# A change to a kernel

A Trainium2 kernel in Tile. Each change is traced through the code before it is run; then its result is given, and at the end why.

## The inputs

From the reference program:

~~~python
D_MODEL = 1024
BATCH = 1
SEQ = 2048
DEPTH = 1
EPS = 1e-6
N_HEADS_ATT = 8
N_KV_HEADS = 2
HEAD_DIM_ATT = 64
GROUP_SIZE = N_HEADS_ATT // N_KV_HEADS
WINDOW = 128
BLOCK = 128
N_HEADS_M = 4
HEAD_DIM_M = 128
CHUNK = 128
CONV_WIDTH = 3
ATT_Q = N_HEADS_ATT * HEAD_DIM_ATT
ATT_KV = N_KV_HEADS * HEAD_DIM_ATT
M_W = N_HEADS_M * HEAD_DIM_M
MIX_WIDTH = ATT_Q + M_W
N_GATES = 4 * N_HEADS_M
IN_SIZES = [ATT_Q, ATT_KV, ATT_KV, M_W, M_W, M_W, M_W, N_GATES]
IN_COLS = int(sum(IN_SIZES))
IN_SPLITS = [int(s) for s in np.cumsum(IN_SIZES)[:-1]]
D_FF = ((8 * D_MODEL // 3 + 255) // 256) * 256
N_MOD = 6
kernel_name = "hymba_style_attn_mlstm_encoder_layer"
_drawn_inputs = setup_inputs
def setup_inputs(seed: int = 0) -> dict:
    key = jax.random.key(seed)
    ks = jax.random.split(key, 20)
    nrm = lambda k, shape, scale: jax.random.normal(k, shape, jnp.float32) * scale
    gain = lambda k, shape: 1.0 + 0.02 * jax.random.normal(k, shape, jnp.float32)
    fb = jnp.linspace(3.0, 6.0, N_HEADS_M, dtype=jnp.float32)
    b_gates = jnp.concatenate([
        nrm(ks[8], (DEPTH, N_HEADS_M), 0.1),
        fb + nrm(ks[9], (DEPTH, N_HEADS_M), 0.1),
        nrm(ks[10], (DEPTH, N_HEADS_M), 0.1),
        fb + nrm(ks[11], (DEPTH, N_HEADS_M), 0.1),
    ], axis=-1)
    return {
        "x": nrm(ks[0], (BATCH, SEQ, D_MODEL), 1.0),
        "c": nrm(ks[1], (BATCH, D_MODEL), 1.0),
        "w_mod": nrm(ks[2], (DEPTH, D_MODEL, N_MOD * D_MODEL), D_MODEL ** -0.5),
        "b_mod": nrm(ks[3], (DEPTH, N_MOD * D_MODEL), 0.02),
        "g_norm1": gain(ks[4], (DEPTH, D_MODEL)),
        "w_in": nrm(ks[5], (DEPTH, D_MODEL, IN_COLS), D_MODEL ** -0.5),
        "conv_w": nrm(ks[6], (DEPTH, CONV_WIDTH, 2 * M_W), CONV_WIDTH ** -0.5),
        "conv_b": nrm(ks[7], (DEPTH, 2 * M_W), 0.02),
        "b_gates": b_gates,
        "sink": nrm(ks[12], (DEPTH, N_HEADS_ATT), 0.5),
        "g_attn_out": gain(ks[13], (DEPTH, ATT_Q)),
        "g_mlstm_out": gain(ks[14], (DEPTH, M_W)),
        "w_out": nrm(ks[15], (DEPTH, MIX_WIDTH, D_MODEL), MIX_WIDTH ** -0.5),
        "g_norm2": gain(ks[16], (DEPTH, D_MODEL)),
        "w_ffn_in": nrm(ks[17], (DEPTH, D_MODEL, 2 * D_FF), D_MODEL ** -0.5),
        "w_ffn_out": nrm(ks[18], (DEPTH, D_FF, D_MODEL), D_FF ** -0.5),
        "g_final": gain(ks[19], (D_MODEL,)),
    }
def setup_inputs(seed=0):
    import zlib
    import numpy as np
    out = dict(_drawn_inputs(seed))
    spreads = {}
    factors = {'g_norm1': 6.535,
     'conv_b': 200.0,
     'sink': 8.0,
     'g_attn_out': 63.798,
     'g_mlstm_out': 100.645,
     'g_norm2': 13.715,
     'g_final': 22.283}
    for name, (base, spread) in spreads.items():
        noise = np.random.default_rng([zlib.crc32(name.encode()), seed]).standard_normal(out[name].shape)
        drawn = base * np.exp(spread * noise) if base else spread * noise
        out[name] = __import__('jax').numpy.asarray(drawn.astype(out[name].dtype))
    for name, factor in factors.items():
        out[name] = (out[name] * factor).astype(out[name].dtype)
    return out
~~~

## The kernel

This version passes the check below. Parts that the changes do not touch are left out, as marked.

~~~python
import math
from collections import deque
from contextlib import ExitStack
from functools import partial
from itertools import chain, cycle
import concourse.bass as bass
import concourse.tile as tile
from concourse import mybir
from concourse.masks import make_identity
from concourse._compat import with_exitstack
F32 = mybir.dt.float32
F32R = mybir.dt.float32r
# ... lines 13 to 19 left out
P = 128
T = 2048
D = 1024
KT = D // P
# ... lines 24 to 26 left out
HA, KV, HD = 8, 2, 64
HM = 4
# ... lines 29 to 36 left out
):
# ... lines 38 to 44 left out
    pp = ctx.enter_context(tc.tile_pool(name="psum", bufs=2, space=PSUM))
# ... lines 46 to 51 left out
    vst_d = dp.tile([T, KV, 2, HD], F32, name="vst_d")
    vaug_d = dp.tile([T, HM, 129], F32, name="vaug_d")
    qk_d = dp.tile([2, HM, NB, P, 512], F32, name="qk_d")
    qst_d = dp.tile([HA, P, T], F32, name="qst_d")
    kst_d = dp.tile([KV, 2, P, T], F32, name="kst_d")
    mxa_d = dp.tile([NT, 512, P], F32, name="mxa_d")
    mxm_d = dp.tile([HM, NT, P, P], F32, name="mxm_d")
    og_d = dp.tile([NT, HM, P, P], F32, name="og_d")
    x1_d = dp.tile([T, D], F32, name="x1_d")
    bc_d = dp.tile([HM, NT, 4, P], F32, name="bc_d")
# ... lines 62 to 77 left out
    gml = cp.tile([P, HM], F32, name="gml")
    O_G1, O_BM, O_G2, O_CB, O_CW, O_GA, O_GM, N_A, N_B = 0, 8, 56, 64, 72, 96, 100, 56, 48
    def rsqrt(pl, v, n, d, tag, bufs=2):
# ... lines 81 to 102 left out
        while any(f is g for f in fill):
            pull()
    def split(src, hi, lo):
        act.activation(hi, src, AF.Copy)
        dve.tensor_tensor(lo, src, hi.bitcast(F32), SUB)
    xs, s2s = ExitStack(), ExitStack()
    hp = ctx.enter_context(tc.tile_pool(name="big", bufs=1, side="left"))
    def big(i, name, shape=(P, 2, 512), dt=F32R):
        return hp.tile(list(shape), dt, tag=f"big{i}", name=name)
    class Kt:
        def __init__(self, n, name):
            self.t = [[big(8 * n + 4 * z + i, name) for i in range(4)] for z in range(2)]
# ... lines 115 to 123 left out
    def scaled(xt, r, on_act=False):
        for i, t in enumerate(xt):
            if on_act:
                act.activation(t, t, AF.Copy, scale=r[:, i:i + 1])
            else:
                dve.tensor_scalar(t, t, r[:, i:i + 1], None, MUL)
    def turned(t, xt, k, tag, gs, shift):
# ... lines 131 to 134 left out
    def turn0(k, tag=None):
        ps = bank(tag or "bd"[k % 2], "trn")
        for i in range(4):
            pe.transpose(ps[:, i * P:(i + 1) * P], xts[0][i][:, k * P:(k + 1) * P], ident)
        return ps
    def kept0(k):
        return raw0[k // 2 - 1][:, k % 2]
    def operand0(k, ps, between=None):
        t = s1.tile([P, 512], F32, tag="ntmp", name="ntmp", bufs=2)
        for o in (hT[0](0, k), t):
            act.activation(o, kept0(k) if ps is None else ps, AF.Identity, bias=mod[:, 0, k:k + 1], scale=gs1[:, k:k + 1])
            if between:
                between()
                between = None
        return t
    def operand_low(k, t):
        dve.tensor_tensor(hT[0](1, k), t, hT[0](0, k).bitcast(F32), SUB)
    def turned_split(pl, xt, k, gs, shift, dst):
        t = pl.tile([P, 512], F32, tag="ntmp", name="ntmp", bufs=2)
        turned(t, xt, k, "bd"[k % 2], gs, shift)
# ... lines 155 to 157 left out
    def load_mod(m, z):
        r = []
        for k in range(0, KT, 2):
            w = big(wm_slots[0], "wmod", (P, 2, 512), F32)
# ... lines 162 to 200 left out
    def cols_steps(c0, cut=False):
# ... lines 202 to 209 left out
        act.activation(hi, r, AF.Copy)
# ... lines 211 to 244 left out
            f()
        if dues:
            if i % 3 == 2 and dues[0][0] <= 0:
                sp.dma_start(*dues.popleft()[1:])
            for r in dues:
                r[0] -= 1
    maskb = cp.tile([P, 2, P], F32, name="maskb")
    s1 = xs.enter_context(tc.tile_pool(name="sx", bufs=2, side="left", reuse_waits="tile"))
    with tc.tile_pool(name="sw", bufs=2, side="right", reuse_waits="tile") as sw:
        hand, pre = ExitStack(), ExitStack()
        others = {getattr(mybir.EngineType, e) for e in ("DVE", "Activation", "Pool", "SP")}
        hand.enter_context(tc.manual_schedule(engines={mybir.EngineType.PE}))
        pre.enter_context(tc.manual_schedule(engines=others))
        c8 = s1.tile([8, P], F32, name="c8", bufs=1)
        rows = [s1.tile([n, P], F32, name="rows", bufs=1) for n in (N_A, N_B)]
        sp.dma_start(c8, c.rearrange("o (a b) -> (o a) b", b=P))
        for src, o, n in ((g_norm1, O_G1, 8), (b_mod, O_BM, 48)):
            act.dma_start(rows[0][o:o + n, :], src.rearrange("o (a b) -> (o a) b", b=P))
        def load_x(n):
            r = [None] * 4
            for i in (0, 3, 1, 2) if n == 2 else range(4):
                t = (big(20 + 4 * n + i, "xt", (P, D), F32) if n in (1, 2) else
                     s1.tile([P, D], F32, tag="x4", name="xt", bufs=4))
                sp.dma_start(t, x[(4 * n + i) * P:(4 * n + i + 1) * P, :])
                r[i] = t
            return r
        xts = [load_x(0)]
        wm = {(m, 0): load_mod(m, 0) for m in (1, 0)}
        ps = bank("a", "colps")
        pe.transpose(ps[:, :KT], c8, ident[:KT, :KT])
        cc8 = s1.tile([P, KT], F32, name="cc8", bufs=1)
        th = s1.tile([P, KT], F32, name="th", bufs=1)
        dve.tensor_copy(cc8, ps[:, :KT])
        act.activation(th, cc8, AF.Tanh, scale=0.5)
        dve.scalar_tensor_tensor(sc_col, th, 1.0, cc8, ADD, MUL)
        dve.tensor_scalar(sc_col, sc_col, 0.5, None, MUL)
        sc_row = big(23, "sc_row", (P, KT, P), F32)
        dve.tensor_copy(sc_row, sc_col.unsqueeze(2).to_broadcast([P, KT, P]))
        def columns_of(z, o, n):
            ps = bank("ac"[z], "colps")
            pe.transpose(ps[:, :n], rows[z], ident[:n, :n])
            dve.tensor_copy(cols[:, o:o + n], ps[:, :n])
        columns_of(0, 0, N_A)
        dve.memset(maskb, 0.0)
        pool.affine_select(maskb[:, 0, :], maskb[:, 0, :], pattern=[[1, P]], compare_op=ALU.is_ge,
                           fill=NEG, base=0, channel_multiplier=-1)
        pool.affine_select(maskb[:, 1, :], maskb[:, 1, :], pattern=[[-1, P]], compare_op=ALU.is_ge,
                           fill=NEG, base=0, channel_multiplier=1)
        bg = sw.tile([P, 16], F32, name="bg", bufs=1)
        NA, NV = 272, 384
        wh = sw.tile([P, KT, NA + NV], F32R, name="wnh", bufs=1)
        wl = sw.tile([P, KT, NA + NV], F32R, name="wnl", bufs=1)
        BD = (slice(0, 4), slice(4, 8))
        def scales(z):
            dve.scalar_tensor_tensor(gs1[:, BD[z]], mod[:, 1, BD[z]], 1.0, cols[:, O_G1 + 4 * z:O_G1 + 4 * z + 4], ADD, MUL)
        def load_nat(z):
            w4 = w_in[z * 512:(z + 1) * 512].rearrange("(k p) c -> p k c", p=P)
            r = [big(16 + 4 * z, "wnr", (P, 4, 144), F32)] + [big(17 + 4 * z + i, "wnr", (P, 2, 512), F32) for i in range(2)]
            sp.dma_start(r[0][:, :, 0:128], w4[:, :, C_VA:C_VA + 128])
            sp.dma_start(r[0][:, :, 128:144], w4[:, :, C_G:C_G + 16])
            for i in range(2):
                sp.dma_start(r[1 + i], w4[:, 2 * i:2 * i + 2, C_VM:C_VM + 512])
            return r
        def nat_part(z, i):
# ... lines 309 to 317 stand in the diff
        def square1(ssq, xt, i):
            jk = s1.tile([P, D], BF16, tag="junk", name="junk", bufs=1)
            act.activation(jk, xt[i], AF.Square, accum_out=ssq[:, i:i + 1])
        def norm1(n, xt, ssq=None):
            hT.append(Kt(n, f"hT{n}"))
            r = rsqrt(s1, squares(s1, xt) if ssq is None else ssq, 4, D, "rs")
            yield True
            for i in range(4):
                scaled([xt[i]], r[:, i:i + 1], n == 1 and i == 3)
            yield True
            for k in range(KT):
                turned_split(s1, xt, k, gs1, mod[:, 0, :], hT[n])
                yield True
        wrow = deque(["big16", "big17", "big18", "big20"])
        rows_todo = deque((m, z) for m in (2, 3, 4, 5) for z in range(2))
        rows_open = deque()
        class ModRow:
            def __init__(self):
                self.m, self.z = rows_todo.popleft()
                self.w, self.hl = [], None
            def load(self):
                for k in range(0, KT, 2):
                    w = (hp if "b" in wrow[0] else sw if "m" in wrow[0] else wp).tile([P, 2, 512], F32, tag=wrow[0], name="wmod", bufs=1)
                    wrow.rotate(-1)
                    sp.dma_start(w, w_mod[k * P:(k + 2) * P, self.m * D + self.z * 512:self.m * D + (self.z + 1) * 512]
                                 .rearrange("(k p) c -> p k c", p=P))
                    self.w.append(w)
            def sums(self):
                self.acc = sw.tile([P, 512], F32, tag="macch" if self.m in (3, 4) and self.z else "macc", name="macc", bufs=1)
                if not self.w:
                    self.load()
                for k in range(KT):
                    w = self.w[k // 2][:, k % 2, :]
                    if k == 0:
                        dve.tensor_scalar(self.acc, w, sc_col[:, 0:1], None, MUL)
                    else:
                        dve.scalar_tensor_tensor(self.acc, w, sc_col[:, k:k + 1], self.acc, MUL, ADD)
            def halves(self):
                self.row = (s1 if self.m == 2 else wp).tile([1, 512], F32, tag="mrow" if self.m == 2 else "oth", name="brow", bufs=1)
                sp.dma_start(self.row, b_mod[:, self.m * D + self.z * 512:self.m * D + (self.z + 1) * 512])
                self.hl = [sw.tile([P, 512], F32R, tag=f"macc{i}", name=f"macc{i}", bufs=1) for i in "hl"]
                split(self.acc, *self.hl)
            def out(self):
                m, z = self.m, self.z
                if self.hl:
                    ps = bank("c", "modrow")
                    for i in range(2):
                        pe.matmul(ps, ones_r, self.hl[i], start=i == 0, stop=i == 1)
                    dve.tensor_tensor(self.row, ps[:1, :], self.row, ADD)
                    sp.dma_start(gate_d[m // 5:m // 5 + 1, z * 512:(z + 1) * 512], self.row)
                else:
                    ps = bank("c", "modps")
                    column_sums(ps, self.acc, ones, True, True)
                    mod_bias(m, z, ps)
        def vec(steps):
            for f in steps:
                if f == "L":
                    rows_open.append(ModRow())
                    rows_open[-1].load()
                elif f == "S":
                    if not rows_open or hasattr(rows_open[-1], "acc"):
                        rows_open.append(ModRow())
                    rows_open[-1].sums()
                elif f == "h":
                    rows_open[0].halves()
                else:
                    rows_open.popleft().out()
        def nat_mm(n, i, pa, pv, ks, by_k=False):
            parts = [(o, cs, k) for o, cs in ((pa[:, :NA], slice(0, NA)), (pv[:, :NV], slice(NA, NA + NV))) for k in ks]
            for o, cs, k in sorted(parts, key=lambda t: t[2]) if by_k else parts:
                lh, ll = (hT[n](s, k, slice(i * P, (i + 1) * P)) for s in (0, 1))
                mm3(o, lh, ll, wh[:, k, cs], wl[:, k, cs], k == 0, k == KT - 1)
                yield True
        wn = [load_nat(0)]
        wm[1, 1] = load_mod(1, 1)
        wm[0, 1] = load_mod(0, 1)
        wn.append(load_nat(1))
        xts.append(load_x(1))
        sp.dma_start(bg, b_gates[0].partition_broadcast(P))
        raw0 = [big(28 + i, "raw0", (P, 2, 512), F32) for i in range(3)]
        for src, o, n in ((g_norm2, O_G2, 8), (conv_b, O_CB, 8), (conv_w[0], O_CW, 24), (g_attn_out, O_GA, 4), (g_mlstm_out, O_GM, 4)):
            sp.dma_start(rows[1][o - N_A:o - N_A + n, :], src.rearrange("o (a b) -> (o a) b", b=P))
        hT.append(Kt(0, "hT0"))
        ssq = squares(s1, xts[0])
        r = rsqrt(s1, ssq, 4, D, "rs")
        s10, s00 = ModSum(1, 0, "c"), ModSum(0, 0, "c")
        def warm(n, tag):
            ps = bank(tag, "warm")
            for _ in range(n):
                pe.matmul(ps[:, :P], ones, ones, start=True, stop=True)
        warm(18, "g")
        s10.pe(0, 1, 3, 5)
        s10.dve(2, 4, 6)
        s10.pe(7)
        scaled(xts[0], r, True)
        s10.total()
        s00.dve(0)
        s10.bias()
        s00.pe(1, 3)
        t0, t1 = turn0(0), turn0(1)
# ... lines 418 to 441 stand in the diff
                pe.matmul(o, hT[0](1, k, ts), wh[:, k, cs], start=False, stop=False)
        s11, s01 = ModSum(1, 1, "d"), ModSum(0, 1, "b")
        raw = []
        def keep():
# ... lines 446 to 459 stand in the diff
        s11.bias()
        s01.pe(6, 7)
        ssq1 = s1.tile([P, 4], F32, tag="ssq", name="ssq")
        for i in range(-1, 2):
            nat_hi(1, i)
        for i in range(-1, 1):
            nat_lo(1, i)
        s01.total()
        products_low(3, parts)
        s01.bias()
        scales(1)
        for k in range(4, KT):
            t = operand0(k, None, partial(nat_hi, 1, k - 4) if k > 5 else None)
            if k < 6:
                i = k - 4
                jk = s1.tile([P, D], BF16, tag="junk", name="junk", bufs=1)
                dve.tensor_tensor_reduce(out=jk, in0=xts[1][i], in1=xts[1][i], op0=MUL, op1=ADD, scale=1.0, scalar=0.0,
                                         accum_out=ssq1[:, i:i + 1])
            if k > 4:
                nat_lo(1, k - 4)
            operand_low(k, t)
            if k < 6:
                products0(k)
        xts.append(load_x(2))
        for i in (2, 3):
            square1(ssq1, xts[1], i)
        gn = cp.tile([P, 2, 2, HM, NT], F32, name="gn")
        bgv = bg.rearrange("p (d y h) -> p y d h", d=2, y=2)
        ssqs = {1: ssq1, 2: s1.tile([P, 4], F32, tag="ssq2", name="ssq", bufs=1)}
# ... lines 489 to 495 stand in the diff
                next(nrm)
                if n:
                    next(nrm)
            if n == 1:
                wrow = deque(["big24", "big25", "big26", "big27"])
                columns_of(1, N_A, N_B)
                dve.tensor_scalar(cvw, cols[:, O_CW:O_CW + 24].rearrange("p (j k) -> p j k", j=3), 0.5, None, MUL)
                dve.tensor_scalar(cvb, cols[:, O_CB:O_CB + KT], 0.5, None, MUL)
                dve.tensor_scalar(gml, cols[:, O_GM:O_GM + HM], 0.5, None, MUL)
            if n + 1 == NB:
                w_first = proj_cols(C_KM)
            for i in range(4):
                tt = 4 * n + i
                if tt < 3:
                    pa, pv = ops[i]
                else:
                    pa, pv = bank("g", "pa"), bank("a", "pv")
                ev = EVERY[n][i]
                if tt == 4:
                    vec("L")
                    xts.append(load_x(3))
                if tt == 5:
                    pre.close()
                for j, _ in enumerate(nat_mm(n, i, pa, pv, range(6 if tt < 3 else 0, KT), tt in (0, 4))):
                    if (tt, j) in SQ2:
                        square1(ssqs[2], xts[2], SQ2.index((tt, j)))
                    if (tt, j) == (4, 9):
                        nrm = norm1(2, xts[2], ssqs[2])
                        next(nrm)
                        next(nrm)
                    if ev and j % ev == ev - 1 or tt == 3 and j in (4, 6, 8, 10, 12, 13, 14, 15):
                        next(nrm, None)
                    if j == KT:
                        vec(VECS.get(tt - 0.5, ""))
                if tt == 10:
                    deque(nrm, 0)
                    wrow = deque(["w1h", "w1l", "wm0", "wm1"])
# ... lines 533 to 540 stand in the diff
                dve.tensor_tensor(vs[:, :, 1, :], pav, vs[:, :, 0, :].bitcast(F32), SUB)
                dve.tensor_tensor(gn[:, :, :, :, tt], pa[:, 128:144].rearrange("p (d y h) -> p y d h", d=2, y=2), bgv, ADD)
                act.activation(va[:, 1:, :128], pv[:, :384].rearrange("p (h d) -> p h d", d=128), AF.Copy)
                if tt == 0:
                    next(nrm)
                pool.memset(va[:, :, 128:129], 1.0)
                vec(VECS.get(tt, ""))
                sp.dma_start(vst_d[tt * P:(tt + 1) * P], vs.bitcast(F32))
                sp.dma_start(vaug_d[tt * P:(tt + 1) * P], va)
        assert not rows_open and not rows_todo
        dve.scalar_tensor_tensor(gs2, mod[:, 4, :], 1.0, cols[:, O_G2:O_G2 + KT], ADD, MUL)
    s2 = s2s.enter_context(tc.tile_pool(name="s2", bufs=2, side="right", reuse_waits="tile"))
    rT, wT, eT, dec = (s2.tile([P, P], F32, name=n, bufs=1) for n in ("rT", "wT", "eT", "dec"))
    def proj_mm(ps, w, n):
        for k in range(KT):
            for i in range(3):
                pe.matmul(ps, w[i == 2][:, k, :], hT[n](i == 1, k), start=(k == 0 and i == 0),
                          stop=(k == KT - 1 and i == 2))
                yield True
    def conv_tile(j, h, ws_=None):
        w = cols_take() if ws_ is None else ws_[0]
        kk = j * HM + h
        w0, w1, w2 = (cvw[:, i, kk:kk + 1] for i in range(3))
        edge = s2.tile([P, 2 * NB], F32, tag="edge", name="edge")
        prev = None
        def finish(a, n):
            t = s2.tile([P, 512], F32, tag="ctanh", name="ctanh")
            act.activation(t, a, AF.Tanh)
            def rest():
                dve.scalar_tensor_tensor(a, t, 1.0, a, ADD, MUL)
                dues.append([6, qk_d[j, h, n], a])
            posts.append([4, rest])
        for n in range(NB):
            ps = bank("g", "gps")
            for i, _ in enumerate(proj_mm(ps, w, n)):
                at_step(n, i, h > 0)
                yield True
            a = s2.tile([P, 512], F32, tag="cacc", name="cacc", bufs=4)
            act.activation(a, ps, AF.Identity, bias=cvb[:, kk:kk + 1], scale=w1)
            act.activation(edge[:, 2 * n:2 * n + 2], ps[:, 0:512:511], AF.Copy)
            if prev is not None:
                act.activation(prev[:, 511:512], edge[:, 2 * n:2 * n + 1], AF.Identity, bias=prev[:, 511:512], scale=w2)
                act.activation(a[:, 0:1], edge[:, 2 * n - 1:2 * n], AF.Identity, bias=a[:, 0:1], scale=w0)
            dve.scalar_tensor_tensor(a[:, 1:], ps[:, :511], w0, a[:, 1:], MUL, ADD)
            dve.scalar_tensor_tensor(a[:, :511], ps[:, 1:], w2, a[:, :511], MUL, ADD)
            if prev is not None:
                posts.append([5, partial(finish, prev, n - 1)])
            prev = a
        posts.append([5, partial(finish, prev, NB - 1)])
    def qk_att(pl, tags, j):
        w = cols_take()
        for n in range(NB):
            ps = bank("g", "gps")
            for i, _ in enumerate(proj_mm(ps, w, n)):
                at_step(n, i)
                yield True
            ts = slice(n * 512, (n + 1) * 512)
            hi = pl.tile([P, 512], F32R, tag=tags[0][0], name="qhi", bufs=tags[0][1])
            lo = pl.tile([P, 512], F32R, tag=tags[1][0], name="qlo", bufs=tags[1][1])
            s = 0.125 if j < 4 else 1.0
            act.activation(hi, ps, AF.Copy, scale=s)
            posts.append([2, partial(dve.scalar_tensor_tensor, lo, ps, s, hi.bitcast(F32), MUL, SUB)])
            for i in range(2):
                rs = slice(i * 64, (i + 1) * 64)
# ... lines 605 to 638 left out
    def load_v(h, n):
        va = s2.tile([P, 4, 129], F32, tag="mv", name="mv", bufs=3)
        sp.dma_start(va, vaug_d[n * 512:(n + 1) * 512, h, :].rearrange("(c p) d -> p c d", p=P))
        return va
# ... lines 643 to 648 left out
    def mlstm(h, nb, nf, last):
# ... lines 650 to 658 left out
        def keys(k_c, cc):
            if cc not in kns:
# ... lines 661 to 663 left out
                act.activation(kns[cc], tp[:, :P], AF.Copy)
            return kns[cc]
        def weighted(d, cc):
# ... lines 667 to 671 left out
            else:
                act.activation(vw, blk[n][-1][:, i, :], AF.Copy, scale=wT[:, rr:rr + 1])
# ... lines 674 to 709 left out
        ends = {NT - 1: 0} if h < HM - 1 else {4 * n + 3: n for n in range(NB)}
# ... lines 711 to 724 left out
        def scores(cc):
# ... lines 726 to 728 left out
            qt, kt, va = blk[n]
            q_c, k_c, va_c = qt[:, i * P:(i + 1) * P], kt[:, i * P:(i + 1) * P], va[:, i, :]
            s = bank("db"[cc % 2], "sps")
# ... lines 732 to 772 left out
        def square(cc):
# ... lines 774 to 776 left out
            if cc in ends:
                later.append([1, partial(norm, ends[cc], n)])
        def norm(n0, n):
            r = rsqrt(s2, ssq[:, 4 * n0:4 * n + 4], 4 * (n + 1 - n0), P, f"mr{n - n0}")
            lag = 2 * (n > n0)
            for j in range(n0, n + 1):
                later.append([j - n0 + lag, partial(scale, j, r[:, 4 * (j - n0):4 * (j - n0) + 4])])
                later.append([3 * (j - n0) + 3 + lag, partial(store, j, out_[j])])
        def scale(j, r):
            pool.tensor_tensor(out_[j], out_[j], r.unsqueeze(2).to_broadcast([P, 4, P]), MUL)
        def store(n, hst):
            tp = bank("b" if h < HM - 1 else "a", "htp")
            for i in range(4):
                pe.transpose(tp[:, i * P:(i + 1) * P], hst[:, i, :], ident)
            act.activation(hst.rearrange("p c t -> p (c t)"), tp, AF.Copy, scale=gml[:, h:h + 1])
# ... lines 792 to 825 left out
    class Unit:
# ... lines 827 to 852 left out
            if i >= self.nk:
                return
            tp = bank("bcc"[i], "atp")
            for g in range(4):
                pe.transpose(tp[:, g * P:(g + 1) * P], self.p[g][:, i * P:(i + 1) * P], ident)
            hi = s3.tile([P, 512], F32R, tag="apth", name="apth", bufs=3)
            lo = s3.tile([P, 512], F32R, tag="aptl", name="aptl", bufs=3)
            split(tp, hi, lo)
            self.pt.append((hi, lo))
        def values(self, i):
            if i >= self.nk:
                return
            if i == 0:
                self.o = bank("d", "ao")
            hi, lo = self.pt[i]
            pe.matmul(self.o, self.v[:, i, :], hi, start=(i == 0), stop=False)
            pe.matmul(self.o, self.v[:, i, :], lo, start=False, stop=(i == self.nk - 1))
            if i == self.nk - 1:
                t = s3.tile([64, 512], F32, tag="at", name="at")
                act.activation(t, self.o[64:128, :], AF.Copy)
                dve.tensor_tensor(t, self.o[0:64, :], t, ADD)
                sp.dma_start(mxa_d[self.bi, self.kv * 256:(self.kv + 1) * 256].rearrange("(g d) t -> d g t", g=4),
                             t.rearrange("d (g t) -> d g t", g=4))
    gbig = s2.tile([P, NT, 129], F32, tag="cb", name="gates", bufs=1)
    free = iter(range(NT))
    def gt(name, w=1):
        t = gbig[:, next(free), :P]
        return t if w == 1 else t[:, :w]
    def gates():
        ps = bank("c", "gps")
        gnf = gn.rearrange("p y d h c -> p y (d h c)")
        for y in range(2):
            pe.transpose(ps[:, y * P:(y + 1) * P], gnf[:, y, :], ident)
        yield 2
        ig, fg = gt("ig"), gt("fg")
        act.activation(fg, ps[:, P:2 * P], AF.Copy)
        act.activation(ig, ps[:, :P], AF.Copy)
        e, u, l, t2 = gt("ge"), gt("gu"), gt("gl"), gt("gt2")
        dve.scalar_tensor_tensor(e, fg, -1.0, fg, MUL, MIN)
        act.activation(e, e, AF.Exp)
        dve.tensor_scalar(u, e, 1.0, None, ADD)
        act.activation(l, u, AF.Ln)
        dve.scalar_tensor_tensor(t2, u, -1.0, e, ADD, SUB)
        dve.reciprocal(u, u)
        dve.tensor_tensor(t2, t2, u, MUL)
        b, r, cm, zr = gt("gb"), gt("grr"), gt("gcm"), gt("gz")
        dve.memset(zr, 0.0)
        rw = s2.tile([1, 3, P], F32, tag="mv", name="rw", bufs=3)
        dve.memset(rw, 0.0)
        dve.tensor_tensor(l, t2, l, SUB)
        dve.scalar_tensor_tensor(l, fg, 0.0, l, MIN, ADD)
        lo_, hi_ = slice(0, 64), slice(64, 128)
        dve.tensor_tensor_scan(b[lo_], ones[lo_], l[lo_], 0.0, MUL, ADD)
        dve.tensor_tensor_scan(b[hi_, ::-1], ones[hi_, ::-1], l[hi_, ::-1], 0.0, MUL, ADD)
        dve.tensor_tensor(r, ig, b, SUB)
        dve.tensor_tensor_scan(cm[lo_], zr[lo_], r[lo_], -3e38, ADD, MAX)
        dve.tensor_tensor_scan(cm[hi_, ::-1], zr[hi_, ::-1], r[hi_, ::-1], -3e38, ADD, MAX)
        st = gt("gst", 2)
        for sl, j in ((lo_, 127), (hi_, 0)):
            dve.tensor_copy(st[sl, 0:1], b[sl, j:j + 1])
            dve.tensor_tensor(st[sl, 1:2], b[sl, j:j + 1], cm[sl, j:j + 1], ADD)
        yield 42
        ps = bank("c", "rps")
        for j in range(2):
# ... lines 917 to 922 stand in the diff
                q = slice(d * 64 + h * NT, d * 64 + (h + 1) * NT)
                o_, b_, a_ = mn[:, q], sr[:, 0, q], sr[:, 1, q]
                if d:
                    o_, b_, a_ = o_[:, ::-1], b_[:, ::-1], a_[:, ::-1]
                dve.tensor_tensor_scan(o_, b_, a_, 0.0, ADD, MAX)
        mpv = rw[:, 0, :].rearrange("o (q c) -> o q c", c=NT)
        mnv = mn.rearrange("o (q c) -> o q c", c=NT)
        dve.tensor_copy(mpv[:, 0:4, 1:], mnv[:, 0:4, :-1])
# ... lines 931 to 938 stand in the diff
        pe.matmul(ps[:, P:2 * P], ones[:1, :], rw[:, 2, :], start=True, stop=True)
        mc = gt("gmc", 2)
        dve.tensor_copy(mc, ps[:, :2])
        act.activation(dec, ps[:, P:2 * P], AF.Copy)
        ux, it, em, wr = gt("gux"), gt("git"), gt("gem"), gt("gwr")
        dve.tensor_scalar(ux, cm, mc[:, 0:1], None, MAX)
        act.activation(it, ux, AF.Exp, bias=mc[:, 0:1], scale=-1.0)
        act.activation(wr, r, AF.Exp, bias=mc[:, 1:2])
        dve.tensor_tensor(em, b, ux, ADD)
# ... lines 948 to 954 stand in the diff
        ps = bank("c", "gps2")
        for j, s in enumerate((r, wr, em)):
            pe.transpose(ps[:, j * P:(j + 1) * P], s, ident)
        for j, o in enumerate((rT, wT, eT)):
            dve.tensor_copy(o, ps[:, j * P:(j + 1) * P])
        yield 1 << 30
    def w_out_load(c_, k):
        r = [s2.tile([P, 2, 256], F32, tag="mqk", name=t, bufs=4) for t in ("bx", "by")]
        for t, k_ in zip(r, (k, k + 4)):
            sp.dma_start(t, w_out[k_ * P:(k_ + 1) * P].rearrange("p (m c) -> p m c", m=2)[:, :, c_ * 256:(c_ + 1) * 256])
        return r
    def w_out_gate(c_):
        gb = (wp.tile([P, 2, 256], F32, tag="oth", name="gb", bufs=1) if c_ else
              s2.tile([P, 2, 256], F32, tag="mv", name="gb", bufs=3))
        for m in range(2):
            sp.dma_start(gb[:, m, :], gate_d[0, m * 512 + c_ * 256:m * 512 + (c_ + 1) * 256].partition_broadcast(P))
        return gb
    def w_out_ops():
        at_ = [(c_, k) for c_ in range(2) for k in range(4)]
        ready, gb = deque([w_out_load(*at_[0])]), [w_out_gate(0)]
        ready.append(w_out_load(*at_[1]))
        gb.append(w_out_gate(1))
        out_ = ()
        for n, (c_, k) in enumerate(at_):
            at = 16 + 26 * n + 10 * (n > 3)
            cs = slice(c_ * 256, (c_ + 1) * 256)
            yield at + 3
            bx, by = ready.popleft()
            pool.tensor_tensor(bx, bx, gb[c_], MUL)
            yield at + 6
            pool.tensor_tensor(by, by, gb[c_], MUL)
            yield at + 8
            for o in out_:
                sp.dma_start(*o)
            yield at + 11
            if 0 < n < len(at_) - 1:
                ready.append(w_out_load(*at_[n + 1]))
            ta = s2.tile([P, 2, 256], F32, tag="bc", name="ts", bufs=3)
            tb = s2.tile([P, 2, 256], F32, tag="hst", name="ts", bufs=4)
            for t, f, g in ((ta[:, 1], bx[:, 1], bx[:, 0]), (tb[:, 0], by[:, 1], bx[:, 1]),
                            (ta[:, 0], by[:, 1], ta[:, 1]), (tb[:, 1], by[:, 0], ta[:, 0])):
                pool.tensor_tensor(t, f, g, SUB)
            yield at + 19
            for u, t in ((0, bx[:, 0]), (1, by[:, 0]), (5, by[:, 1])):
                sp.dma_start(wo_d[u, k][:, cs], t)
            out_ = [(wo_d[2:4, k, :, cs].rearrange("u p c -> p u c"), ta), (wo_d[4, k][:, cs], tb[:, 0]), (wo_d[6, k][:, cs], tb[:, 1])]
        yield at + 34
        for o in out_:
            sp.dma_start(*o)
        yield 1 << 30
    w_second = proj_cols(C_QM)
    win = ExitStack()
    steps = [gates(), w_out_ops()]
    due = [0, next(steps[1])]
    win.enter_context(tc.manual_schedule(engines={getattr(mybir.EngineType, e) for e in ("DVE", "Activation", "Pool", "SP")}))
    third = []
    cols_next.extend([C_QM + P] + [c + h * P for h in (2, 3) for c in (C_KM, C_QM)] + [C_QA + j * P for j in (4, 0, 1, 2, 3)]
                     + [C_OM + h * P for h in range(HM)])
    convs = [[conv_tile(j, h, ([w_first], [w_second])[1 - j] if h == 0 else third if (j, h) == (1, 1) else None) for j in (1, 0)]
             for h in range(HM)]
    for h in range(HM):
        fill.extend(convs[h])
    for i in range(2 * 96 + 60):
        for j, g in enumerate(steps):
# ... lines 1019 to 1032 left out
    for h in range(HM):
# ... lines 1034 to 1038 left out
        mlstm(h, 3, 9 if h < HM - 1 else 8, last)
# ... lines 1040 to 1070 left out
    TO = [4 * n + i for n in BO for i in range(4)]
# ... lines 1072 to 1076 left out
    def start_wo(u):
        hl = [[big(4 * u + 2 * z + i, "wo") for i in range(2)] for z in range(2)]
# ... lines 1079 to 1081 left out
    def wo_hi(u, j):
        hi, lo = (t[j] for t in wo[u])
        act.activation(hi, lo.bitcast(F32), AF.Copy)
# ... lines 1085 to 1091 left out
    class Pair:
        def __init__(self, p):
            self.tt = TO[2 * p]
            self.pl = mx if p else w0
            self.ops = {}
        def load_a(self):
            self.a = (big(31, "ma", (P, 2, 4, P), F32) if self.tt in (TO[6], TO[12]) else
                      self.pl.tile([P, 2, 4, P], F32, tag="ma", name="ma"))
            sp.dma_start(self.a.rearrange("p i k t -> p (i k) t"),
                         mxa_d.rearrange("n (k p) t -> (n k) p t", p=P)[4 * self.tt:4 * self.tt + 8].rearrange("a p t -> p a t"))
        def load_m(self):
            self.m = self.pl.tile([P, 2, 4, P], F32, tag="mm", name="mm")
            for i in range(2):
                sp.dma_start(self.m[:, i], mxm_d[:, self.tt + i].rearrange("h p t -> p h t"))
        def load_gate(self):
            self.og = wp.tile([P, 2, 4, P], F32, tag="wraw", name="og", bufs=1)
            sp.dma_start(self.og.rearrange("p i k t -> p (i k) t"), og_d[self.tt:self.tt + 2].rearrange("i h p t -> p (i h) t"))
# ... lines 1109 to 1143 left out
        def hi(self, u):
            self.ops[u] = mring_tile(("mA11", "mA12", "mS2", "mS1", "mS3", "mS4", "mA22")[u])
            act.activation(self.ops[u][:, 0, :], self.part(u), AF.Copy)
# ... lines 1147 to 1175 left out
    order = [(bi, kv) for kv in range(KV) for bi in range(NT)]
# ... lines 1177 to 1221 left out
    def load_xr(tt):
        xr = mx.tile([P, D], F32, tag="xr", name="xr", bufs=5)
        sp.dma_start(xr, x[tt * P:(tt + 1) * P, :])
# ... lines 1225 to 1232 left out
    def out_proj(pr, xr, after):
        M0, M1 = slice(0, 512), slice(512, 1024)
        b1, b2, b5 = bank("g", "ops"), bank("c", "ops"), bank("a", "ops")
        for u, (ps, first, i, m) in enumerate(((b1, True, 0, M0), (b2, True, 0, M0), (b1, False, 0, M1), (b5, True, 1, M1),
                                               (b1, False, 1, M1), (b5, False, 0, M1), (b1, False, 1, M0))):
            w, (hi, lo) = pr.ops[u], wo[u]
            for k in range(4):
# ... lines 1240 to 1242 left out
                if k == 3:
                    dve.tensor_tensor(xr[i][:, m], xr[i][:, m], ps, ADD)
                    if u > 4:
                        i = u - 5
                        sp.dma_start(x1_d[(pr.tt + i) * P:(pr.tt + i + 1) * P, :], xr[i])
# ... lines 1248 to 1256 left out
    xr = [load_xr(nxt.tt)]
# ... lines 1258 to 1276 left out
    xr.append(load_xr(nxt.tt + 1))
# ... lines 1278 to 1289 left out
    class Rows:
# ... lines 1291 to 1297 left out
        def scale(self, r):
            for i in range(2):
                act.activation(self.xr[i], self.xr[i], AF.Copy, scale=r[:, i:i + 1])
# ... lines 1301 to 1306 left out
        def turn(self, k):
            t = self.new()
            ps = bank("bd"[self.n % 2], "trn")
# ... lines 1310 to 1316 left out
        def step(self, i):
# ... lines 1318 to 1335 left out
            if i in (20, 25):
                g = 2 * (i > 20)
                b11, b12, b22 = self.t[g], self.b12, self.b22
                t1 = wp.tile([P, 512], F32, tag="oth", name="n1", bufs=1) if g else self.new()
                dve.tensor_tensor(t1, b12, b11, SUB)
                dve.tensor_tensor(b11, b22, t1, SUB)
                pool.tensor_tensor(b12, b22, b12, SUB)
                t4 = self.t[g + 1]
                self.done = [("B22", g, b22), ("T1", g, t1), ("T2", g, b11), ("T3", g, b12)]
# ... lines 1345 to 1353 left out
    def norm2(hh, z, tags, lead):
# ... lines 1355 to 1370 left out
        for i in range(4):
            act.activation(xt[i], xt[i], AF.Copy, scale=r[:, i:i + 1])
            yield True
        if z == 0:
            for k in range(KT):
                t = new()
                turned(t, xt, k, tags[k % 2], gs2, mod[:, 3, :])
                yield True
                sp.dma_start(op["B11" if k < 4 else "B21"][k % 4], t)
        else:
            for k in range(4):
# ... lines 1382 to 1384 left out
                turned(b12, xt, k, tags[0], gs2, mod[:, 3, :])
                yield True
                turned(b22, xt, k + 4, tags[1], gs2, mod[:, 3, :])
# ... lines 1388 to 1397 left out
    def refill_ops(hh, ahead=None):
# ... lines 1399 to 1403 left out
        def start(u):
            hls.append([[big(4 * u + 2 * z + i, OPS[u]) for i in range(2)] for z in range(2)])
            if u not in ahead:
                fetch(u, [t.bitcast(F32) for t in hls[u][1]])
        def finish(u, part=slice(None)):
            raw_ = ahead.get(u) or [t.bitcast(F32) for t in hls[u][1]]
            for f, hi, lo in list(zip(raw_, *hls[u]))[part]:
                act.activation(hi, f, AF.Copy)
# ... lines 1412 to 1415 left out
    ring = deque([("big", f"big{i}") for i in range(28, 32)] + [("w", f"w{i}{z}") for i in (1, 0) for z in "hl"]
                 + [("xp", f"r{i}") for i in range(4)])
    pools = {"w": wp, "big": hp}
# ... lines 1419 to 1433 left out
    def weights(raw, early=False, last_first=False):
        g, a21, a22 = raw
        a11, a12 = g[:, :512], g[:, 512:]
        ws_ = {}
        def part(n, f):
            t = ws_[n] = ring_tile(n)
            act.activation(t[:, 0, :], f, AF.Copy)
# ... lines 1441 to 1463 left out
        yield [ws_[n] for n in ("A11", "A12", "S2", "S1", "S3", "S4", "A22")]
# ... lines 1465 to 1478 left out
    for p in range(NPR):
# ... lines 1480 to 1482 left out
        after = lambda u: None
# ... lines 1484 to 1493 left out
        for i in range(28):
            if i == 0 and p:
                xr0.append(load_xr(cur.tt + 1))
            if i == 9 and nxt:
                xr = [load_xr(nxt.tt)]
# ... lines 1499 to 1511 left out
            elif nxt:
                if i == 2:
                    root = nxt.columns()
                if i == 3:
                    parts = [(root, 2, 512)] + ([(prev.ssq, 2, D)] if prev else [])
                    r = rsqrt(mx, parts, 2 * len(parts), None, f"ar{len(parts)}")
# ... lines 1518 to 1533 left out
            if nx2:
# ... lines 1535 to 1538 left out
                if i == st["sq"][0]:
                    sq = big(30, "msq", (P, 2, 4, P), F32)
# ... lines 1541 to 1563 left out
    with tc.tile_pool(name="ff", bufs=1, side="right", reuse_waits="tile") as ff:
# ... lines 1565 to 1574 left out
        def pair(hh, j, ws_, hop, after=lambda u: None, then=lambda u: None, low_last=False, eng=pool):
# ... lines 1576 to 1588 left out
            s1_, g0, t0, u2, c5, u3 = (ot(n) for n in ("s1", "g0", "t0", "u2", "c5", "u3"))
            ps1, ps2, ps5 = bank("g", "fp"), bank("c", "fp"), bank("a", "fp")
            prod(0, ps1, True)
            act.activation(s1_, ps1, AF.Copy)
# ... lines 1593 to 1597 left out
            act.activation(u2, ps1, AF.Copy)
            act.activation(t0, g0, AF.Tanh, scale=0.5)
            dve.scalar_tensor_tensor(g0, t0, 1.0, g0, ADD, MUL)
            then(2)
            prod(3, ps5, True)
            act.activation(c5, ps5, AF.Copy)
            then(3)
            prod(4, ps1)
            act.activation(u3, ps1, AF.Copy)
# ... lines 1607 to 1610 left out
            act.activation(t0, u2, AF.Tanh, scale=0.5)
            dve.scalar_tensor_tensor(u2, t0, 1.0, u2, ADD, MUL)
# ... lines 1613 to 1641 left out
        norms = deque([norm2(1, 0, "bd", 4), norm2(1, 1, "bd", 1)])
# ... lines 1643 to 1648 left out
        raw, = raws
        ahead1 = None
        for n, (hh, j) in enumerate(units[:-1]):
# ... lines 1652 to 1655 left out
            else:
                more_w = weights(raw, False, n == 0)
            STEPS = (0, 0, 0, 2, 2, 1, 2) if n == 0 else (0, 0, 1, 1, 2, 2, 1)
            def beside(u):
                nonlocal nxt_w, raw, ahead1
# ... lines 1661 to 1669 left out
                if u == 6 and wseq:
                    raw = load_raw(wseq.popleft())
# ... lines 1672 to 1681 left out
        wring = deque([("big", f"big{i}") for i in (29, 30, 31, 28)])
# ... lines 1683 to 1690 left out
        def split_a(ah, al):
            act.activation(ah, al.bitcast(F32), AF.Copy)
# ... lines 1693 to 1696 left out
        def split_w(f):
            w = from_ring(wring, "w2", (P, 2, 512))
            act.activation(w[:, 0, :], f, AF.Copy)
# ... lines 1700 to 1703 left out
        def load_w2(b, k):
            if b < 2:
                if k < 2:
                    t = xp.tile([P, 512], F32, tag="n2", name="w2n", bufs=5)
                else:
                    if b == 0:
                        W2[2][k, "x"] = big(k, "w2x", dt=F32)
# ... lines 1711 to 1713 left out
            else:
                if k % 2 == 0:
                    W2[2][k // 2, "y"] = big(KH + k // 2, "w2y", dt=F32)
# ... lines 1717 to 1779 left out
        def x1_row(tt, slot):
            t = big(slot, "x1r", (P, D), F32)
            sp.dma_start(t, x1_d[tt * P:(tt + 1) * P, :])
# ... lines 1783 to 1797 left out
        def row1(i):
            tt = TO[8 * (i // 4) + 4 + i % 4]
            xr = x1_row(tt, i % 2)
# ... lines 1801 to 1808 left out
            sp.dma_start(out[tt * P:(tt + 1) * P, :], z)
# ... lines 1810 to 1817 left out
        def evac(u, i, ps):
            if u == "A11":
                ra.append(big(16 + i, "ra", (P, D), F32))
            if u == "S3":
                rb.append(big(24 + i, "rb", (P, D), F32) if i < 4 else
# ... lines 1823 to 1833 left out
            else:
                row0_half(i, 0, ps)
                tt = TO[8 * (i // 4) + i % 4]
                r = root(sq0[i][:, 0:1], sq0[i][:, 1:2])
                act.activation(a[:, M[1]], a[:, M[1]], AF.Copy, scale=r[:, 0:1])
                dve.scalar_tensor_tensor(a[:, M[0]], a[:, M[0]], r[:, 0:1], gfb[0], MUL, MUL)
                sp.dma_start(out[tt * P:(tt + 1) * P, :], a)
        eight = "gacbdcag"
        FIRST = ("A11", "S1", "A12")
        for u in ("A11", "S2", "S3", "A22", "S1", "S4", "A12"):
# ... lines 1844 to 1846 left out
            if u == "A12":
                wring.extend([("big", f"big{i}") for i in range(11, 16)])
# ... lines 1849 to 1860 left out
            if u == "A12":
                aring.extendleft(("ff", "xt") if i is None else ("big", f"big{i}")
# ... lines 1863 to 1892 left out
~~~

## The check

Each version is built for the chip and then run in the instruction-level simulator with its race detector on. The run must end, and the outputs must be finite and agree with the reference within bounds. A version can fail by a data race, a semaphore race, a deadlock, NaN or inf, wrong values, a read of memory that it has not written, or a refusal by the build. The simulator fills memory that was never written with NaN and refuses most reads of bytes that still belong to an earlier tile. Tile gives a tile its slot at its first write; tiles of one tag take their slots in the order in which the code first writes them, while other ready work may be reordered; a deadlock over slots is found when the kernel is built.

## Change 1, to the kernel above

~~~diff
--- before.py
+++ after.py
@@ -309,9 +309,11 @@
             if i < 0:
                 return BD[z], slice(0, 144), wn[z][0]
             return 4 * z + i, slice(144, NA + NV), wn[z][1 + i // 2][:, i % 2]
+        def nat_hi_args(z, i):
+            k, hc, v = nat_part(z, i)
+            return wh[:, k, hc], v
         def nat_hi(z, i):
-            k, hc, v = nat_part(z, i)
-            act.activation(wh[:, k, hc], v, AF.Copy)
+            act.activation(*nat_hi_args(z, i), AF.Copy)
         def nat_lo(z, i):
             k, hc, v = nat_part(z, i)
             dve.tensor_tensor(wl[:, k, hc], v, wh[:, k, hc].bitcast(F32), SUB)
@@ -418,24 +420,22 @@
         s00.dve(2, 4, 5, 6)
         s00.pe(7)
         s00.total()
-        t2 = turn0(2, "g")
-        warm(4, "c")
-        nat_hi(0, -1)
-        nat_lo(0, -1)
+        warm(5, "g")
         s00.bias()
         scales(0)
-        dve.tensor_copy(kept0(2), t2)
         ops = {i: (bank("gga"[i], "pa"), bank("acc"[i], "pv")) for i in range(3)}
         def products0(k, turned=(), low=True):
             parts = [(ops[i][m][:, :w], slice(i * P, (i + 1) * P), slice(o, o + w))
                      for i in range(3) for m, w, o in ((0, NA, 0), (1, NV, NA))]
+            if not k:
+                parts = parts[1::2] + parts[::2]
             for z, w in enumerate((wh, wl)):
                 for o, ts, cs in parts:
                     pe.matmul(o, hT[0](0, k, ts), w[:, k, cs], start=k == 0 and not z, stop=False)
-            r = [(t, turn0(t, "db"[t % 2])) for t in turned[:1]]
+            r = [(t, turn0(t, "bd"[t % 2])) for t in turned[:1]]
             if low:
                 products_low(k, parts)
-            r += [(t, turn0(t, "db"[t % 2])) for t in turned[1:]]
+            r += [(t, turn0(t, "bd"[t % 2])) for t in turned[1:]]
             return r, parts
         def products_low(k, parts):
             for o, ts, cs in parts:
@@ -446,14 +446,17 @@
             for k, ps in raw:
                 act.activation(kept0(k), ps, AF.Copy)
         for k in range(4):
-            t = operand0(k, (t0, t1, None, None)[k], partial(nat_hi, 0, k))
+            t = operand0(k, (t0, t1, None, None)[k], partial(nat_hi, 0, k if k else -1))
+            if not k:
+                dve.tensor_copy(*nat_hi_args(0, 0))
             nat_lo(0, k)
+            if not k:
+                nat_lo(0, -1)
             operand_low(k, t)
             keep()
-            raw, parts = products0(k, ((3, 4), (5,), (6,), (7,))[k], k < 3)
+            raw, parts = products0(k, ((2, 3), (4, 5), (6, 7), ())[k], k < 3)
             if k:
                 s11.dve(*((0, 1, 2), (3,), (4, 5, 6))[k - 1])
-        keep()
         s11.pe(7)
         s11.total()
         s01.dve(*range(6))
@@ -489,7 +492,7 @@
         VECS = {4.5: "S", 5.5: "h", 6: "SO", 7: "h", 7.5: "SO", 8.5: "SO", 10.5: "SO", 11.5: "S", 12: "O", 12.5: "SO", 13.5: "hS", 14: "O",
                 14.5: "h", 15: "O"}
         SQ2 = ((4, 0), (4, 2), (4, 4), (4, 6))
-        EVERY = ((0, 0, 0, 0), (0, 5, 5, 5), (0, 0, 2, 0), (0, 0, 0, 0))
+        EVERY = ((0, 0, 0, 0), (0, 0, 3, 4), (0, 0, 2, 0), (0, 0, 0, 0))
         for n in range(NB):
             if n in (0, 2):
                 nrm = norm1(n + 1, xts[n + 1], ssqs.get(n + 1))
@@ -533,8 +536,11 @@
                     xs.close()
                     wp = ctx.enter_context(tc.tile_pool(name="w", bufs=1, side="left", reuse_waits="tile"))
                     wslots.extend([(wp, 0), (wp, 1)])
-                vs = sw.tile([P, KV, 2, HD], F32R, tag="vs", name="vs")
-                va = sw.tile([P, HM, 129], F32, tag="va", name="va")
+                if tt == 2:
+                    vs, va = big(19, "vs", (P, KV, 2, HD)), big(31, "va", (P, HM, 129), F32)
+                else:
+                    vs = sw.tile([P, KV, 2, HD], F32R, tag="vs", name="vs")
+                    va = sw.tile([P, HM, 129], F32, tag="va", name="va")
                 pav = pa[:, :128].rearrange("p (k d) -> p k d", k=KV)
                 act.activation(vs[:, :, 0, :], pav, AF.Copy)
                 act.activation(va[:, 0, :128], pa[:, 144:272], AF.Copy)
@@ -917,6 +923,7 @@
             pe.matmul(ps[:1, j * P:(j + 1) * P], st[:, j:j + 1], ident, start=True, stop=True)
         sr = s2.tile([1, 3, P], F32, tag="mv", name="sr", bufs=3)
         act.activation(sr[:, 0:2].rearrange("o j r -> o (j r)"), ps[:1, :2 * P], AF.Copy)
+        yield 49
         mn = sr[:, 2]
         for d in range(2):
             for h in range(HM):
@@ -931,8 +938,9 @@
         dve.tensor_copy(mpv[:, 4:8, :-1], mnv[:, 4:8, 1:])
         dve.tensor_tensor(rw[:, 1, :], sr[:, 0, :], mn, SUB)
         dve.tensor_tensor(rw[:, 2, :], rw[:, 1, :], rw[:, 0, :], ADD)
+        yield 82
         act.activation(rw[:, 2, :], rw[:, 2, :], AF.Exp)
-        yield 72
+        yield 92
         ps = bank("c", "cps")
         for j in range(2):
             pe.matmul(ps[:, j:j + 1], rw[:, j, :], ones[:1, 0:1], start=True, stop=True)
@@ -948,7 +956,7 @@
         act.activation(em, em, AF.Exp, scale=-1.0)
         dve.tensor_scalar(it, it, float(128 ** -0.5), None, MUL)
         dve.tensor_scalar(ux, ux, -1.0, None, MUL)
-        yield 96
+        yield 116
         for d, sl in ((0, lo_), (1, hi_)):
             sp.dma_start(bc_d[:, :, d, :].rearrange("h c t -> (h c) t"), ux[sl])
             sp.dma_start(bc_d[:, :, 2 + d, :].rearrange("h c t -> (h c) t"), it[sl])
~~~

### Trace

1. Hunks in order.
 - (a) `nat_hi_args` factored out of `nat_hi`: returns a `wh` slice and the raw tile slice.
 - (b) `t2 = turn0(2, "g")`, `warm(4, "c")`, the early `nat_hi/nat_lo(0, -1)` and the DVE copy into `kept0(2)` go; `warm(5, "g")` comes in. `products0(0)` issues the `pv` parts first. Transposes move from "db" to "bd" parity.
 - (c) The k loop: `nat_hi(0, -1)` runs inside `operand0(0)`, a DVE copy makes `wh[:, 0, 144:656]`, `nat_lo(0, -1)` follows; turned lists become (2,3),(4,5),(6,7),(); the final `keep()` goes.
 - (d) `EVERY[1]` becomes (0,0,3,4).
 - (e) At `tt == 2`, `vs` goes in tag big19 and `va` in big31 instead of the `sw` tags.
 - (f) `gates()` gains `yield 49` and `yield 82`; 72 becomes 92, 96 becomes 116.

2. (a) and the DVE copy. `nat_part(0, 0)` gives `wh[:, 0, 144:656]` and `wn[0][1][:, 0]`, both [P, 512]; unpacking gives (out, in), then `AF.Copy`. `dve.tensor_copy` takes the same pair, SBUF to SBUF. The F32R output is a type that DVE already writes in `nat_lo`. Legal.

3. Are all `wh` and `wl` bytes for k=0 written before `products0(0)`? `nat_hi(0, -1)` covers columns 0:144 for k 0..3, the DVE copy covers 144:656, and `nat_lo(0, 0)` and `nat_lo(0, -1)` cover `wl`. For k=1..3, `k if k else -1` gives `nat_hi(0, k)`. Nothing is left unwritten. The reordered parts at k=0 each own a bank, and each gets `start=k == 0 and not z` once per bank, so accumulation is unaffected.

4. Does the transpose chain cycle? `t0` is in "b" and `t1` in "d".
 - k=0: `turn0(2)` takes "b", after `operand0(0)` has read `t0`. `turn0(3)` takes "d" and must wait for `operand0(1)` on ACT, which comes later in code. That ACT work needs `t1`, `mod`, `gs1` and a second `ntmp` slot, and no PE work behind `turn0(3)`, so it proceeds.
 - k=1: `keep()` copies 2 and 3, then `turn0(4)` and `turn0(5)` reuse b and d.
 - k=2: `operand0(2)` reads `kept0(2)`, written at k=1; `keep()` copies 4 and 5, then 6 and 7 are turned.
 - k=3: `operand0(3)` reads `kept0(3)`; `keep()` copies 6 and 7; the turned list is empty, so `raw` ends empty and the removed `keep()` would have done nothing.
 All of 2..7 are kept before the k=4..7 loop reads them.

5. `warm(5, "g")`: tag g is written in the order warm 18, warm 5, `ops[0]`, `ops[1]`. The second "g" tile used to be `t2`, so the count is the same; tag c has one tile fewer. The warm tiles are touched only by PE. No new wait arises.

6. (d) `norm1(2)` is made at (tt 4, j 9) and advanced twice there, leaving eight `turned_split` steps. tt=6 with ev 3 advances at j=2,5,8,11,14, five times; tt=7 with ev 4 at j=3,7,11,15, four times. Nine advances cover eight steps and the end, as the old three times three did. `hT[2]` is complete before tt=8.

7. (e) Who holds big31 at tt=2? `big` makes `hp.tile(..., tag=f"big{i}")` in a pool with `bufs=1`, so each tag has one slot. `load_x(2)` uses `big(20 + 4 * n + i, "xt", (P, D), F32)` for n=2: tags 28, 29, 30, 31, with i=3 at big31. `xts.append(load_x(2))` stands before `for n in range(NB)`, so the DMA writing `xts[2][3]` comes first in code order and takes the slot.

8. When is `xts[2][3]` finished with? `SQ2 = ((4, 0), (4, 2), (4, 4), (4, 6))` runs `square1(ssqs[2], xts[2], ...)` at tt=4; index 3, that is `xts[2][3]`, falls at j=6. Then `norm1(2, xts[2], ssqs[2])` scales it at (4, 9), and `turned_split` passes `xt` on for the transposes of tt=6 and tt=7. Its release comes only after those accesses.

9. Can `va` get its slot? At tt=2, its first write is `act.activation(va[:, 0, :128], pa[:, 144:272], AF.Copy)` on ACT. That needs big31 free, hence needs `square1` on `xts[2][3]`, also ACT, two trips later. Could ACT take the square first? `pre.enter_context(tc.manual_schedule(engines=others))` includes Activation and is closed only by `if tt == 5: pre.close()`. So ACT keeps code order through tt=4, and the write at tt=2 stands before the square at tt=4. PE and SP cannot break this: the missing release itself needs an ACT instruction queued behind the blocked one. The cycle is closed on every schedule.

10. Might `va` come ahead of the load? Tiles of one tag are first written in code order, and SP is also under the manual schedule, so `load_x(2)` precedes. `vs` in big19: `load_nat` takes 16 to 18 and 20 to 22, and `hT[2]` (16 to 19) is written later; the `wm_slots` values are left out. Size is no issue: `va` is 2064 bytes per partition against a 4096-byte slot.

11. (f) `sr` and `rw` are both written before the new yields, and the "c" bank `rps` is read by ACT before `yield 49`. Yield values rise: 2, 42, 49, 82, 92, 116, below the 252 trips of the fill loop. The loop body that serves them is left out. Nothing printed breaks.

12. Ranking: the transpose reshuffle, `EVERY` and the gate yields close. The `va` tile in big31 waits for a tile one of whose remaining readers, the square at tt=4, stands behind it on the same in-order ACT stream. That is certain and met when slots are assigned, so a build-time deadlock is forecast.

Verdict before the run: it deadlocks (chance of passing: 4 in 100).

### Result

The version deadlocked.

~~~text
DeadlockException: Deadlock detected!
Tile va_679 (needed by I-685, InstMemset from kernel.py::552) is waiting for a slot of tag 'big31' of pool 'big' (bufs=1); all of that tag's slots are held by xt_582.
Tile trn_736 (needed by I-737, InstMatmult from kernel.py::133) is waiting for a slot of tag 'b' of pool 'psum' (bufs=1); all of that tag's slots are held by trn_706.
Tile brow_1226 (needed by I-1227, InstDMACopy from kernel.py::359) is waiting for a slot of tag 'mrow' of pool 'sx' (bufs=1); all of that tag's slots are held by brow_1064.
Tile wmod_1695 (needed by I-1696, InstDMACopy from kernel.py::344) is waiting for a slot of tag 'wm0' of pool 'sw' (bufs=1); all of that tag's slots are held by wmod_1606.
Tile wmod_1697 (needed by I-1698, InstDMACopy from kernel.py::344) is waiting for a slot of tag 'wm1' of pool 'sw' (bufs=1); all of that tag's slots are held by wmod_1608.
If the tiles on a line above must be live at the same time, raise bufs= for their tag or give some of them another tag.
  line 1896, in kernel: with _tile.TileContext(nc) as tc:
~~~

## Trying a fix

Steps 7 to 9 found this. `va_679` is the `tt == 2` tile; `xt_582` is `xts[2][3]`, holding 'big31' until accesses from `tt == 4` onward. The report names the memset as the waiting write. 'big18' is idle there: `load_nat(0)`'s last tile is consumed, and `hT[2]` comes later.

~~~diff
--- before.py
+++ after.py
@@ -538,5 +538,5 @@
                     wslots.extend([(wp, 0), (wp, 1)])
                 if tt == 2:
-                    vs, va = big(19, "vs", (P, KV, 2, HD)), big(31, "va", (P, HM, 129), F32)
+                    vs, va = big(19, "vs", (P, KV, 2, HD)), big(18, "va", (P, HM, 129), F32)
                 else:
                     vs = sw.tile([P, KV, 2, HD], F32R, tag="vs", name="vs")
~~~

`nat_hi(0, 2)`, `nat_hi(0, 3)` and their `nat_lo` readers all precede the token loop, so big18 is free for `va`. Its store stands well before `hT[2]` is written, and `va` needs 2064 of the slot's 4096 bytes. `vs` keeps big19. The later waits in the message look like followers of the blocked stream. The left-out slot lists and the moved gate steps, never reached by a run, are the remaining risk. Chance of passing: 83 in 100.

The patched version passed the check.

The run confirms that moving `va` to big18 cures the fault for the check, with the rest of the change kept; the patched version was not run on a chip. `vs` stays in big19 and nothing of the change is given up. The slot of big21, whose `load_nat(1)` tile is also used up before the token loop, looks like another place. The transposes, `EVERY` and the gate yields passed together, so none is proven alone.

## Why change 1 failed

The deciding rule is that a tag with `bufs=1` has one slot, held until its tile's last access, while an engine under `manual_schedule` keeps code order. It comes from the code and the message. Before the change, the `tt == 2` tile used the `sw` pool's own `va` tag with two slots, so it waited only for the store of the `tt == 0` tile, which stands earlier.

On a chip. The build stops while the instructions are being ordered, so no program exists and nothing reaches a chip.

The trace in hindsight. The forecast was right, by the real cause; steps 7 to 9 decided it.

Step 9 puts the wait on `va`'s "first write"; in code order that is the ACT write, but the message names the memset on Pool. The ACT write needs the same slot, so the cycle stands.

Step 10 is false in "`hT[2]` (16 to 19)": `8 * n + 4 * z + i` with n=2 gives 16 to 23.

Step 11 is loose in "`sr` and `rw` are both written before the new yields": `mn`, which is `sr[:, 2]`, is first written after `yield 49`, and `rw`, only cleared before it, gets its values after it.

Steps 10 and 11 leaned on left-out lines. The patched version, keeping every other hunk, passed with the transposes, `EVERY` and the yields in it, which settles them together for the check.

To carry over. When a tile is moved into a borrowed tag with `bufs=1`, list the tag's tiles in code order and find every access of the one before. If one of them stands behind a write of the new tile on the same engine under `manual_schedule`, or depends on work that does, the slot cannot come free. Here that access is the ACT square of `xts[2][3]`, although later readers stand on PE.
